# A change to a kernel

A Trainium2 kernel in raw Bass. Each change is traced through the code before it is run; then its result is given, and at the end why.

## The inputs

From the reference program:

~~~python
D_MODEL = 1024
BATCH = 1
SEQ = 1024
DEPTH = 1
DEC_BATCH = 1
DEC_SEQ = 64
PAST_LEN = 2048
CHUNK = 64
D_RNN = 1024
N_RNN_HEADS = 16
RNN_BLOCK = D_RNN // N_RNN_HEADS
CONV_W = 4
LRU_C = 8.0
N_HEADS = 16
HEAD_DIM = 64
D_ATTN = N_HEADS * HEAD_DIM
Q_BLOCK = 128
N_GROUPS = 4
EXPERTS_PER_GROUP = 8
N_EXPERTS = N_GROUPS * EXPERTS_PER_GROUP
TOP_K = 2
D_EXPERT = 512
MOE_BLOCK = 128
EPS = 1e-6
NEG_INF = -1e30
D_IN = 2 * D_RNN + 3 * D_ATTN + N_HEADS + 2 * D_MODEL
SPLIT_POINTS = (D_RNN, 2 * D_RNN, 2 * D_RNN + D_ATTN, 2 * D_RNN + 2 * D_ATTN, 2 * D_RNN + 3 * D_ATTN,
                2 * D_RNN + 3 * D_ATTN + N_HEADS, 2 * D_RNN + 3 * D_ATTN + N_HEADS + D_MODEL)
kernel_name = "hawk_fox_hier_moe_stream_step"
~~~

The reference program's inputs, by name, type and shape:

~~~text
x_prompt: float32 [1, 1024, 1024]
x_sample: float32 [1, 64, 1024]
cache_k: float32 [1, 1, 2048, 16, 64]
cache_v: float32 [1, 1, 2048, 16, 64]
cache_logf: float32 [1, 1, 2048, 16]
state_conv: float32 [1, 1, 3, 1024]
state_rglru: float32 [1, 1, 1024]
norm1_g: float32 [1, 1024]
w_in: float32 [1, 1024, 7184]
conv_w: float32 [1, 4, 1024]
conv_b: float32 [1, 1024]
w_a: float32 [1, 16, 64, 64]
b_a: float32 [1, 1024]
w_x: float32 [1, 16, 64, 64]
b_x: float32 [1, 1024]
lru_lambda: float32 [1, 1024]
b_f: float32 [1, 16]
q_norm_g: float32 [1, 64]
k_norm_g: float32 [1, 64]
w_rnn_out: float32 [1, 1024, 1024]
w_attn_out: float32 [1, 1024, 1024]
w_o: float32 [1, 1024, 1024]
norm2_g: float32 [1, 1024]
w_route_group: float32 [1, 1024, 4]
b_route_group: float32 [1, 4]
w_route_expert: float32 [1, 1024, 32]
b_route_expert: float32 [1, 32]
w_gate_e: float32 [1, 32, 1024, 512]
w_up_e: float32 [1, 32, 1024, 512]
w_down_e: float32 [1, 32, 512, 1024]
~~~

## The kernel

This version passes the check below. Parts that the changes do not touch are left out, as marked.

~~~python
import concourse.bass as bass
from concourse import mybir
from contextlib import ExitStack
F32 = mybir.dt.float32
F32R = mybir.dt.float32r
BF16 = mybir.dt.bfloat16
I32 = mybir.dt.int32
U32 = mybir.dt.uint32
ALU = mybir.AluOpType
ACT = mybir.ActivationFunctionType
X_AXIS = mybir.AxisListType.X
P = 128
D = 1024
KT = D // P
T_PROMPT, T_SAMPLE, PAST = 1024, 64, 2048
# ... lines 16 to 20 left out
BANK = 512
# ... lines 22 to 25 left out
HEADS, HD = 16, 64
# ... lines 27 to 29 left out
GROUPS, PER_GROUP = 4, 8
EXPERTS = GROUPS * PER_GROUP
F_EXP = 512
FT = F_EXP // P
TOP_K = 2
CAP = 96
OVER_MAX = TOP_K * T_ALL // CAP
BLOCKS_MAX = (EXPERTS + OVER_MAX + 1) // 2 * 2
SLOTS = BLOCKS_MAX * CAP
# ... lines 39 to 47 left out
class Chain:
    def __init__(self, eng, sem, base=0):
        self.eng, self.sem, self.base, self.n = eng, sem, base, 0
    def __call__(self, ins, tell=None):
# ... lines 52 to 54 left out
        if tell is not None:
# ... lines 56 to 58 left out
def alone(eng, g):
    eng.sem_inc(g.apart, 1)
# ... lines 61 to 67 left out
def log1p_steps(nc, chain, out, z, s, s2, acc):
    v = nc.vector
    chain(v.tensor_scalar(s, z, 2.0, None, ALU.add))
# ... lines 71 to 73 left out
    chain(v.tensor_scalar(acc, s2, 1.0 / 17.0, 1.0 / 15.0, ALU.mult, ALU.add))
    for k in (13, 11, 9, 7, 5, 3, 1):
        chain(v.tensor_tensor(acc, acc, s2, ALU.mult))
        chain(v.tensor_scalar(acc, acc, 1.0 / k, None, ALU.add))
    chain(v.scalar_tensor_tensor(out, acc, 2.0, s, ALU.mult, ALU.mult))
LOG1P_STEPS = 5 + 14 + 1
def normalize(nc, g):
    with ExitStack() as ctx:
        sb = lambda name, shape, dt=F32: ctx.enter_context(nc.sbuf_tensor(name, shape, dt))
# ... lines 83 to 100 left out
        with nc.Block() as block:
# ... lines 102 to 117 left out
            def _(act):
                def round_tile(t):
                    act.wait_ge(xT_taken, t + 1)
                    nc.scalar.copy(g.xh[:, :, t * P:(t + 1) * P], scaled[:, t % 2, :, :]).then_inc(xh_ready, 1)
# ... lines 122 to 136 left out
            def _(pool):
# ... lines 138 to 144 left out
                chain(nc.gpsimd.affine_select(out=g.before[:, :], in_=g.ones[:, :], compare_op=ALU.is_gt, fill=0.0,
# ... lines 146 to 166 left out
            def _(dve):
# ... lines 168 to 178 left out
                for t in range(NT):
                    dve.wait_ge(sq_ready, t + 1)
                    chain(nc.vector.tensor_scalar(rstd[:, t:t + 1], ss[:, t:t + 1], 1.0 / D, EPS, ALU.mult, ALU.add))
# ... lines 182 to 193 left out
def forget_gates(nc, g):
    with ExitStack() as ctx:
        sb = lambda name, shape, dt=F32: ctx.enter_context(nc.sbuf_tensor(name, shape, dt))
# ... lines 197 to 215 left out
        with nc.Block() as block:
# ... lines 217 to 264 left out
            def _(act):
                act.wait_ge(f_loaded, 48)
                nc.scalar.copy(wf_parts[0][:, :, :], w_f[:, :, :]).then_inc(wf_rounded, 1)
                act.wait_ge(fT_ready, 1)
                nc.scalar.copy(f_T[:, :], new_ps[:, 0:T_PAD]).then_inc(fT_taken, 1)
                for n in range(3):
                    act.wait_ge(g.w_loaded[n], 16)
                    nc.scalar.copy(g.w_parts[0][:, :, n * P:(n + 1) * P], g.w_raw[n % 2][:, :, :]).then_inc(g.w_rounded, 1)
                act.wait_ge(e_asked, 1)
                nc.scalar.activation(e[:, :], e[:, :], ACT.Exp).then_inc(e_ready, 1)
                nc.scalar.copy(c_parts[:, 2, :], ones_row[:, 0:T_PROMPT]).then_inc(c_split, 1)
                act.wait_ge(sums_ready, 1)
                nc.scalar.copy(c_parts[:, 0, :], neg_c_p[:, :]).then_inc(c_split, 1)
                nc.scalar.copy(cs_parts[:, 0, :], neg_c_s[:, :]).then_inc(c_split, 1)
            @block.vector
            def _(dve):
# ... lines 281 to 286 left out
                chain(v.tensor_tensor(z[:, 0:F].rearrange("p (t h) -> p t h", h=HEADS),
                                      f_ps[:, 0:F].rearrange("p (t h) -> p t h", h=HEADS),
                                      b_f[:, :].unsqueeze(1).to_broadcast([P, NT, HEADS]), ALU.add))
# ... lines 290 to 308 left out
def recurrent(nc, g):
    GATE_UNITS = 2 * len(CHUNKS)
    Y_CLEARS = 3
    Y_ROWS = (SLOTS - (EXPERTS - 1) * CAP) // (KT * Y_CLEARS)
    assert Y_ROWS <= P and Y_ROWS * Y_CLEARS * KT == SLOTS - (EXPERTS - 1) * CAP
    with ExitStack() as ctx:
        sb = lambda name, shape, dt=F32: ctx.enter_context(nc.sbuf_tensor(name, shape, dt))
# ... lines 316 to 321 left out
        H = CONV_W - 1
# ... lines 323 to 342 left out
        with nc.Block() as block:
# ... lines 344 to 380 left out
            def _(pool):
                nc.gpsimd.memset(zrows[:, :], 0.0).then_inc(zrows_ready, 1)
                pool.wait_ge(zrows_ready, 1)
                with pool.Fori(0, KT) as c:
                    pool.wait_ge(ux_ready, c + 1)
                    alone(pool, g)
                    for j in range(Y_CLEARS):
                        pool.dma_start(g.slot_y[bass.ds(c * (Y_CLEARS * Y_ROWS) + ((EXPERTS - 1) * CAP + j * Y_ROWS), Y_ROWS), :],
# ... lines 389 to 427 left out
            def _(act):
                def round_x(c):
                    act.wait_ge(x_loaded, c * 16 + 16)
                    nc.scalar.copy(wx_split[0][:, :, :], w_x[:, :, :]).then_inc(x_rounded, 1)
                def round_g(c):
                    act.wait_ge(g_loaded, c * 16 + 16)
                    nc.scalar.copy(wg_split[0][:, :, :], w_g[:, :, :]).then_inc(g_rounded, 1)
                def step(c, more):
# ... lines 436 to 438 left out
                    chain(nc.scalar.copy(conv_in[:, H:H + 2 * THIRD].rearrange("p (j t) -> p j t", t=THIRD), ux_ps[:, 0:2, 0:THIRD]))
                    chain(nc.scalar.copy(conv_in[:, H + 2 * THIRD:H + T_PROMPT], ux_ps[:, 2, 0:T_PROMPT - 2 * THIRD]))
                    chain(nc.scalar.copy(conv_in[:, 2 * H + T_PROMPT:], ux_ps[:, 2, T_PROMPT - 2 * THIRD:T_ALL - 2 * THIRD]))
                    for j in range(H):
                        at = H + T_PROMPT + j
                        chain(nc.scalar.copy(conv_in[:, at:at + 1], vec(V_HIST + j)), conv_ready if j == H - 1 else None)
                    if more:
                        round_x(c + 1)
                    else:
                        act.wait_ge(g.gate_loaded, KT * 16 + 16)
                        nc.scalar.copy(wx_split[0][:, :, :], w_x[:, :, :]).then_inc(g.gate_rounded, 1)
# ... lines 450 to 477 left out
            def _(dve):
# ... lines 479 to 489 left out
                def step(c, more):
# ... lines 491 to 494 left out
                    for dst, n, src in parts:
                        chain(v.tensor_scalar(u_sb[:, dst:dst + n], conv_in[:, src + H:src + H + n], vec(V_CONV + H),
                                              vec(V_CONVB), ALU.mult, ALU.add))
                    for j in range(H):
                        for dst, n, src in parts:
                            chain(v.scalar_tensor_tensor(u_sb[:, dst:dst + n], conv_in[:, src + j:src + j + n],
                                                         vec(V_CONV + j), u_sb[:, dst:dst + n], ALU.mult, ALU.add))
# ... lines 502 to 513 left out
                    chain(v.scalar_tensor_tensor(v_sb[:, :], v_sb[:, :], 1.0, th_sb[:, :], ALU.add, ALU.mult), var_ready)
# ... lines 515 to 518 left out
                    chain(v.tensor_tensor_scan(h_sb[:, 0:T_PROMPT], a_sb[:, 0:T_PROMPT], i_sb[:, 0:T_PROMPT], 0.0,
                                               ALU.mult, ALU.add))
                    chain(v.tensor_tensor_scan(h_sb[:, T_PROMPT:T_ALL], a_sb[:, T_PROMPT:T_ALL], i_sb[:, T_PROMPT:T_ALL],
                                               vec(V_H0), ALU.mult, ALU.add))
                    for n, at in enumerate((T_PROMPT - 1, T_ALL - 1)):
                        chain(v.tensor_copy(tails[:, 2 * H + n, bass.ds(c, 1)], h_sb[:, at:at + 1]))
# ... lines 525 to 537 left out
def project(nc, g, sems, call, branch, w_out, gate_col, add, tag):
    with ExitStack() as ctx:
        sb = lambda name, shape, dt=F32: ctx.enter_context(nc.sbuf_tensor(tag + name, shape, dt))
# ... lines 541 to 549 left out
        before = call * KT
# ... lines 551 to 556 left out
        with nc.Block() as block:
            @block.sync
            def _(sp):
# ... lines 560 to 565 left out
                for k in range(KT):
                    if k == 2 * (1 - call):
                        sp.wait_ge(g_split, before + 1)
                        load_p(0)
                    sp.dma_start(b_raw[:, k, :], branch[k]).then_inc(b_loaded[load_of(k)], 16)
                with sp.Fori(0, KT - 1) as c:
                    sp.wait_ge(p_split, before + c + 1)
                    alone(sp, g)
                    load_g(c + 1)
                    sp.wait_ge(g_split, before + c + 2)
# ... lines 576 to 581 left out
            def _(pe):
# ... lines 583 to 591 left out
                def gate(c):
                    pe.wait_ge(g_split, before + c + 1)
                    pe.wait_ge(sig_ready, before + c + 1)
                    one_product(gate_ps, wg_split, (g.xh, g.xl)).then_inc(gate_ready, 1)
                def proj(c):
                    pe.wait_ge(p_split, before + c + 1)
                    pe.wait_ge(proj_taken, before + c + 1)
                    for k in range(KT):
                        pe.wait_ge(b_split, before + k + 1)
# ... lines 601 to 611 left out
            def _(act):
                def round_g(c):
                    act.wait_ge(g_loaded, (before + c) * 16 + 16)
                    nc.scalar.copy(wg_split[0][:, :, :], w_raw[:, :, :]).then_inc(g_rounded, 1)
                def round_p(c):
                    act.wait_ge(p_loaded, (before + c) * 16 + 16)
                    nc.scalar.copy(wp_split[0][:, :, :], w_raw[:, :, :]).then_inc(p_rounded, 1)
                def step(c, more):
                    act.wait_ge(gate_ready, before + c + 1)
                    act.wait_ge(b_split, before + KT)
                    act.wait_ge(proj_taken, before + c + 1)
                    nc.scalar.activation(thirds(sig[:, :]), gate_ps[:, :, 0:THIRD], ACT.Sigmoid).then_inc(sig_ready, 1)
                    if more:
                        round_g(c + 1)
                        act.wait_ge(proj_ready, before + c + 1)
                        round_p(c + 1)
                    elif call == 0:
                        act.wait_ge(g.x_loaded, 16)
                        nc.scalar.copy(wg_split[0][:, :, :], w_raw[:, :, :]).then_inc(g.x_rounded, 1)
                if call == 0:
                    round_g(0)
                for k in range(KT):
# ... lines 634 to 636 left out
                    nc.scalar.copy(b_parts[0][:, k, :], b_raw[:, k, :]).then_inc(b_rounded, 1)
# ... lines 638 to 641 left out
            def _(dve):
                v = nc.vector
                def rest_g(c):
                    dve.wait_ge(g_rounded, before + c + 1)
                    v.tensor_tensor(wg_split[1][:, :, :], w_raw[:, :, :], wg_split[0][:, :, :], ALU.subtract).then_inc(g_split, 1)
                def rest_p(c):
                    dve.wait_ge(p_rounded, before + c + 1)
                    v.tensor_tensor(wp_split[1][:, :, :], w_raw[:, :, :], wp_split[0][:, :, :], ALU.subtract).then_inc(p_split, 1)
                V_STEPS = 2 if add else 1
                def step(c, more):
# ... lines 652 to 657 left out
                    dve.wait_ge(proj_ready, before + c + 1)
                    dve.wait_ge(sig_ready, before + c + 2)
                    m = g.mT[:, bass.ds(c, 1), 0:T_WIDE].rearrange("p o t -> p (o t)")
                    if add:
                        chain(v.tensor_tensor(thirds(sig[:, :]), thirds(sig[:, :]), proj_ps[:, :, 0:THIRD], ALU.mult))
                        chain(v.tensor_tensor(m, m, sig[:, :], ALU.add), proj_taken)
# ... lines 664 to 670 left out
                for k in range(KT):
                    if k == 2 * (1 - call):
                        rest_p(0)
                    dve.wait_ge(b_rounded, before + k + 1)
# ... lines 675 to 678 left out
def attend(nc, g):
# ... lines 680 to 724 left out
    with ExitStack() as ctx:
        sb = lambda name, shape, dt=F32: ctx.enter_context(nc.sbuf_tensor(name, shape, dt))
# ... lines 727 to 733 left out
        high = sb("qk_high", [P, 2, 2, T_PROMPT], F32R)
        cross = sb("qk_cross", [P, 2, 2, T_PROMPT], F32R)
        q_s, k_s = sb("q_s", [P, P]), sb("k_s", [P, T_SAMPLE])
        which, c_past, c_tail = sb("which", [4, P], F32R), sb("c_past", [4, PAST], F32R), sb("c_tail", [4, T_SAMPLE], F32R)
# ... lines 738 to 769 left out
        high_ready, cross_ready, copy_ready = ([sem(f"{n}_ready{h}") for h in range(2)] for n in ("high", "cross", "copy"))
# ... lines 771 to 778 left out
        with nc.Block() as block:
# ... lines 780 to 837 left out
            def _(pool):
                po = nc.gpsimd
                def load_c(p, h):
                    pool.dma_start(high[HD:HD + 3, h, 1, :], g.c_rows[bass.ds(p * 2 + h, 1)].rearrange("o r t -> (o r) t"))\
                        .then_inc(c_loaded[h], 16)
                def load_c_stream(p):
                    for r in range(2):
                        src = g.c_stream[r, bass.ds(p * 2, 2), :]
                        pool.dma_start(c_past[2 * r:2 * r + 2, :], src[:, 0:PAST]).then_inc(cs_loaded, 16)
                        pool.dma_start(c_tail[2 * r:2 * r + 2, :], src[:, PAST:]).then_inc(cs_loaded, 16)
# ... lines 848 to 860 left out
                def copy_high(p, h, c):
# ... lines 862 to 864 left out
                    po.tensor_copy(cross[0:HD, h, 0, cols], high[0:HD, h, 0, cols]).then_inc(copy_ready[h], 1)
# ... lines 866 to 872 left out
                pool.dma_start(g.which[:, :].rearrange("r c -> (r c)").unsqueeze(0), high[0:1, 1, 1, 0:BANK]).then_inc(which_stored, 16)
# ... lines 874 to 925 left out
            def _(pe):
# ... lines 927 to 945 left out
                def max_chunk(n):
# ... lines 947 to 950 left out
                    last = te.matmul(max_ps[:, 0:w], high[0:HD + 2, h, 0, t * P:(t + 1) * P], high[0:HD + 2, h, 1, c0:c0 + w],
# ... lines 952 to 977 left out
                def step(i, ahead):
# ... lines 979 to 984 left out
                    def score(s):
# ... lines 986 to 1000 left out
                        te.matmul(out[:, 0:q1 - q0], high[0:HD + 3, h, 1, j * P:(j + 1) * P], high[0:HD + 3, h, 0, q0:q1],
# ... lines 1002 to 1140 left out
            def _(act):
                sc = nc.scalar
                def take_tile(p, t, acc, first=False):
                    act.wait_ge(qkv_ready, p * NT + t + 1)
                    alone(act, g)
                    sc.copy(v_next[:, t, :], acc[:, 2 * P:QKV]).then_inc(tile_taken, 1)
                    sc.copy(qk_sb[:, t, :, :], acc[:, 0:2 * P].rearrange("p (n d) -> p n d", n=4)).then_inc(tile_taken, 1)
# ... lines 1148 to 1152 left out
                    sc.activation(squares[:, :, :], qk_sb[:, t, :, :], ACT.Square).then_inc(squared, 1)
                def round_w(p, n):
                    act.wait_ge(w_loaded[n], p * 16 + 16)
                    alone(act, g)
                    sc.copy(w_parts[0][:, :, n * P:(n + 1) * P], w_raw[n % 2][:, :, :]).then_inc(w_rounded, 1)
                def root(p, half):
# ... lines 1159 to 1161 left out
                    sc.activation(rstd[:, t0:t1, :], rstd[:, t0:t1, :], ACT.Sqrt).then_inc(rstd_ready, 1)
                def take_qk(h, b, bank):
                    cols = slice(2 * b * P, (2 * b + 2) * P)
                    by_z = turn_ps[0:HD, bank, :].rearrange("p (n z c) -> p z n c", n=2, z=2)
                    sc.copy(high[0:HD, h, :, cols].rearrange("p z (n c) -> p z n c", n=2), by_z).then_inc(chain_a, 1)
                    sc.copy(cross[HD:P, h, 1, cols].rearrange("p (n c) -> p n c", n=2), by_z[:, 1, :, :]).then_inc(high_ready[h], 1)
                def take_rows(u, bank):
                    h, c = UNITS[u]
                    sc.copy(high[HD:HD + 3, h, 0, c * BANK:(c + 1) * BANK], turn_ps[HD:HD + 3, bank, :]).then_inc(rows_ready, 1)
                act.wait_ge(chain_g, 10)
                sc.copy(high[0:1, 1, 1, 0:BANK], out_T[0:1, 0:BANK]).then_inc(ones_ready, 1)
                for h in range(2):
                    ones = sc.copy(high[HD:HD + 3, h, 0, :].rearrange("p (t c) -> p t c", c=P),
# ... lines 1175 to 1195 left out
                def step(i, ahead, more):
                    use = TURNS if ahead else TURNS_LAST
                    def exp(s):
# ... lines 1199 to 1204 left out
                        sc.activation(probsT[s % 2][:, 0:q1 - q0], st_ps[s % 2][:, 0:q1 - q0], ACT.Exp).then_inc(exp_ready, 1)
# ... lines 1206 to 1210 left out
                    def fill(item):
# ... lines 1212 to 1220 left out
                        elif what == "qs":
                            bank = await_turn(item)
                            for h in range(2):
                                sc.copy(q_s[rows_of(h), rows_of(h)], turn_ps[rows_of(h), bank, 0:HD]).then_inc(chain_a, 1)
                            sc.copy(k_s[:, :], turn_ps[:, bank, P:P + T_SAMPLE]).then_inc(qs_ready, 1)
# ... lines 1226 to 1228 left out
                        elif what == "past":
                            bank = await_turn(item)
                            sc.copy(kT_past[:, n * BANK:(n + 1) * BANK], turn_ps[:, bank, :]).then_inc(turn_taken[bank], 1)
                        elif what == "ss":
# ... lines 1233 to 1236 left out
                            sc.activation(probs_s[n][:, 0:w], turn_ps[:, bank, 0:w], ACT.Exp, bias=neg_max[:, n:n + 1],
# ... lines 1238 to 1241 left out
                        elif what == "root":
                            root(i + 1, n)
                            sc.activation(warm[:, n:n + 1], g.ident[:, 0:1], ACT.Exp).then_inc(chain_a, 1)
                        elif what == "w" and more:
                            round_w(i + 2, n)
                        elif what == "sp":
                            bank = await_turn(item)
                            rows, w = (P, BANK) if n < TAIL else (T_SAMPLE, P)
                            sc.copy(turned_s[n][0:rows, 0:w], turn_ps[0:rows, bank, 0:w]).then_inc(sp_ready, 1)
# ... lines 1251 to 1253 left out
                            if n == TAIL:
                                act.wait_ge(scale_asked, i + 1)
                                alone(act, g)
                                sc.activation(scale[:, :], neg_max[:, 0:NP], ACT.Exp, bias=neg_max[:, NP:NP + 1], scale=-1.0)\
                                    .then_inc(scale_ready, 1)
                    x = 0
                    sc.activation(warm[:, 2:3], g.ident[:, 0:1], ACT.Exp).then_inc(chain_a, 1)
# ... lines 1261 to 1287 left out
            def _(dve):
# ... lines 1289 to 1306 left out
                def mean(chain, p, half):
# ... lines 1308 to 1310 left out
                    chain(v.tensor_scalar(rstd[:, t0:t1, :], rstd[:, t0:t1, :], 1.0 / HD, EPS, ALU.mult, ALU.add))
# ... lines 1312 to 1319 left out
                def take_cross(p, h, b, bank):
# ... lines 1321 to 1325 left out
                    for z in range(2):
                        into = slice(HD, P) if z == 0 else slice(0, HD)
                        v.tensor_tensor(halves(cross[into, h, z, cols]), by_z[:, z, :, :], halves(high[0:HD, h, z, cols]),
                                        ALU.subtract).then_inc(cross_ready[h], 1)
                def maximum(i, n):
                    u, t, c0 = MAXES[n]
                    w = min(BANK, (t + 1) * P - c0)
                    taken = n if i is None else max_count(i, n)
# ... lines 1334 to 1360 left out
                def step(i, ahead):
                    use = TURNS if ahead else TURNS_LAST
                    chain = Chain(dve, chain_v, i * V_STEPS + V_FIRST)
                    def take_out(n):
# ... lines 1365 to 1374 left out
                        into = out_T[mine, c * BANK + n0:c * BANK + n1]
                        chain(v.reciprocal(into, out_ps[u % 2][other, n0:n1]))
                        chain(v.tensor_tensor(into, out_ps[u % 2][mine, n0:n1], into, ALU.mult), out_taken if q == OUTS - 1 else None)
# ... lines 1378 to 1382 left out
                    def fill(item):
# ... lines 1384 to 1413 left out
                        elif what == "sum":
# ... lines 1415 to 1421 left out
                            for c in range(1, NP):
                                chain(v.scalar_tensor_tensor(o_s, o_part[:, c, :], scale[:, c:c + 1], o_s, ALU.mult, ALU.add),
# ... lines 1424 to 1447 left out
class RouteTables:
    def __init__(self, nc, ctx):
        OVER = BLOCKS_MAX - EXPERTS
        sb = lambda name, shape, dt=F32: ctx.enter_context(nc.sbuf_tensor("t_" + name, shape, dt))
        self.bias = sb("bias", [P, GROUPS + EXPERTS])
        self.counting, self.numbers = sb("counting_i", [P, CAP], I32), sb("numbers_i", [P, NT], I32)
# ... lines 1454 to 1456 left out
        self.ones_e = sb("ones_e", [P, EXPERTS])
def merge(nc, g, x1, xn2, logits, tables):
    R = GROUPS + EXPERTS
    with ExitStack() as ctx:
        sb = lambda name, shape, dt=F32: ctx.enter_context(nc.sbuf_tensor("m_" + name, shape, dt))
# ... lines 1462 to 1468 left out
        turned_sb = [raw[:, 0, :].rearrange("p (k t) -> p k t", k=KT) for raw in w_raw]
# ... lines 1470 to 1485 left out
        with nc.Block() as block:
            @block.sync
            def _(sp):
# ... lines 1489 to 1496 left out
                sp.dma_start(tables.bias[:, GROUPS:], row(g.b_route_expert[0]).to_broadcast([P, EXPERTS])).then_inc(r_loaded, 16)
# ... lines 1498 to 1556 left out
            def _(act):
                sc = nc.scalar
                chain = Chain(act, chain_a)
                def take(t):
# ... lines 1561 to 1563 left out
                    chain(sc.copy(turned_sb[t % 2][:, :, :], turn_ps[:, :, :]), turn_taken)
                def round_m(t):
                    if t >= 2:
                        act.wait_ge(prod_ready, t - 1)
                    sc.copy(m_parts[t % 2][0][:, :, 0:rows(t)], g.mT[:, :, t * P:t * P + rows(t)]).then_inc(m_rounded, 1)
                round_m(0)
                for n in range(W_PARTS):
                    act.wait_ge(w_loaded[n % 2], 16 * (n // 2 + 1))
                    sc.copy(w_o[0][:, ks_of(n), :], w_raw[n % 2][:, :, :]).then_inc(w_rounded, 1)
                round_m(1)
                for t in range(NT):
# ... lines 1575 to 1579 left out
                    chain(sc.activation(xn2[:, t, :], x1[:, t, :], ACT.Square, accum_out=ss[:, t:t + 1]), sq_ready)
                    act.wait_ge(mean_ready, t + 1)
                    chain(sc.activation(ss[:, t:t + 1], ss[:, t:t + 1], ACT.Sqrt), rstd_ready)
                    take(t)
            @block.vector
            def _(dve):
# ... lines 1586 to 1600 left out
                chain(v.tensor_scalar(tables.down4[:, :], tables.ramp[:, 0:GROUPS], -1.0, float(GROUPS), ALU.mult, ALU.add))
                chain(v.tensor_scalar(tables.down8[:, :], tables.ramp[:, 0:PER_GROUP], -1.0, float(PER_GROUP), ALU.mult, ALU.add))
                chain(v.tensor_scalar(tables.steps[:, :], tables.ramp[:, 1:BLOCKS_MAX - EXPERTS + 1], float(CAP), None, ALU.mult))
                for t in range(NT):
                    dve.wait_ge(prod_ready, t + 1)
                    n = rows(t)
                    chain(v.tensor_tensor(x1[0:n, t, :], x1[0:n, t, :], prod[0:n, t % 2, :], ALU.add), x1_ready)
# ... lines 1608 to 1610 left out
                    chain(v.tensor_scalar(ss[:, t:t + 1], ss[:, t:t + 1], 1.0 / D, EPS, ALU.mult, ALU.add))
# ... lines 1612 to 1617 left out
                chain(v.tensor_tensor(logits[:, :, :], logits[:, :, :], tables.bias[:, :].unsqueeze(1).to_broadcast([P, NT, R]), ALU.add))
def route(nc, g, w, s, tables, logits, gates, slots, passes, expert_of, tokens):
    OVER = BLOCKS_MAX - EXPERTS
    WIDE = tokens.shape[1]
    with ExitStack() as ctx:
        sb = lambda name, shape, dt=F32: ctx.enter_context(nc.sbuf_tensor("q_" + name, shape, dt))
        ramp, number, steps, ones_e = tables.ramp, tables.number, tables.steps, tables.ones_e
        down4, down8 = tables.down4, tables.down8
        resume, after_or_at = sb("resume", [P, EXPERTS, NT]), sb("after_or_at", [P, P])
# ... lines 1627 to 1634 left out
        both, run = sb("both", [P, EXPERTS, NT]), sb("run", [P, EXPERTS, NT])
        weighed = sb("weighed", [P, NT, EXPERTS])
        over, over_end, over_start = sb("over", [P, EXPERTS]), sb("over_end", [P, EXPERTS]), sb("over_start", [P, EXPERTS])
        compared = sb("compared", [P, EXPERTS, OVER])
        rank, expert, start, times, block_of, slot_f = (sb(n, [P, TOP_K, NT]) for n in
                                                        ("rank", "expert", "start", "times", "block_of", "slot_f"))
        ge = sb("ge", [P, TOP_K * NT, OVER])
        pass_cmp, pass_sum = sb("pass_cmp", [1, OVER // 2]), sb("pass_sum", [1, 1])
        table_f = sb("table_f", [1, BLOCKS_MAX])
# ... lines 1644 to 1649 left out
        W = NT * EXPERTS
        with nc.Block() as block:
            @block.sync
            def _(sp):
                for c in range(PIECES):
                    w.load(sp, g, c, 0)
# ... lines 1656 to 1664 left out
            def _(act):
# ... lines 1666 to 1669 left out
                for c in range(RING):
                    act.wait_ge(w.loaded[c], 16)
                    nc.scalar.copy(s.w_hi[c][:, :], w.raw[c][:, :]).then_inc(s.wh_ready, 1)
            @block.tensor
            def _(pe):
# ... lines 1675 to 1678 left out
                nc.tensor.matmul(counts_ps[:, 1, 0:EXPERTS], g.ones[:, :], run[:, :, NT - 1], start=True, stop=True).then_inc(counts_ready, 1)
# ... lines 1680 to 1685 left out
            def _(dve):
                v, chain = nc.vector, Chain(dve, chain_v)
                tt, ts = v.tensor_tensor, v.tensor_scalar
                wide = lambda ap: ap.unsqueeze(1).to_broadcast([P, NT, EXPERTS])
# ... lines 1690 to 1694 left out
                chain(tt(after_or_at[:, :], g.before[:, :], g.ones[:, :], ALU.subtract))
# ... lines 1696 to 1704 left out
                chain(v.scalar_tensor_tensor(wide8[:, :, :], pick[0][:, :, :], NEG, inner[:, :, :], ALU.mult, ALU.add))
# ... lines 1706 to 1712 left out
                chain(tt(both[:, :, :].rearrange("p e t -> p t e"), flat[0], flat[1], ALU.add))
# ... lines 1714 to 1716 left out
                chain(v.tensor_tensor_scan(whole(run[:, :, :]), whole(resume[:, :, :]), whole(both[:, :, :]), 0.0,
                                           ALU.mult, ALU.add), both_ready)
                chain(tt(s3[:, :], s3[:, :], s1[:, :], ALU.subtract), exp_asked)
                for n in range(TOP_K):
                    chain(tt(weighed[:, :, :], flat[n], wide(ramp[:, 0:EXPERTS]), ALU.mult))
                    chain(v.reduce_sum(expert[:, n, :], weighed[:, :, :], axis=X_AXIS))
                dve.wait_ge(counts_ready, 1)
                ranks = counts_ps[:, 0, 0:W].rearrange("p (e t) -> p t e", t=NT)
                chain(tt(compared[:, :, :], counts_ps[:, 1, 0:EXPERTS].unsqueeze(2).to_broadcast([P, EXPERTS, OVER]),
                         steps[:, :].unsqueeze(1).to_broadcast([P, EXPERTS, OVER]), ALU.is_gt))
                chain(v.reduce_sum(over[:, :], compared[:, :, :], axis=X_AXIS))
                chain(v.tensor_tensor_scan(over_end[:, :], ones_e[:, :], over[:, :], 0.0, ALU.mult, ALU.add))
# ... lines 1729 to 1737 left out
                chain(v.scalar_tensor_tensor(two(rank), two(times), -float(CAP), two(rank), ALU.mult, ALU.add))
                chain(tt(two(block_of), two(start), two(times), ALU.add))
                chain(tt(two(block_of), two(block_of), two(expert), ALU.subtract))
                chain(ts(two(block_of), two(block_of), float(EXPERTS - 1), None, ALU.add))
                chain(ts(two(slot_f), two(times), 1.0, None, ALU.min))
                chain(tt(two(block_of), two(block_of), two(slot_f), ALU.mult))
                chain(tt(two(block_of), two(block_of), two(expert), ALU.add))
                both_of = number_of[:, :, :, :].rearrange("p s t b -> p (s t) b")
                chain(tt(row_of[:, :, :], two(rank).unsqueeze(2).to_broadcast([P, TOP_K * NT, CAP]),
                         ramp[:, :].unsqueeze(1).to_broadcast([P, TOP_K * NT, CAP]), ALU.is_equal))
                chain(tt(both_of, two(block_of).unsqueeze(2).to_broadcast([P, TOP_K * NT, WIDE]),
                         ramp[:, 0:WIDE].unsqueeze(1).to_broadcast([P, TOP_K * NT, WIDE]), ALU.is_equal))
                for n in range(TOP_K):
                    chain(tt(number_of[:, n, :, :], number_of[:, n, :, :].bitcast(F32),
                             number[:, :].unsqueeze(2).to_broadcast([P, NT, WIDE]), ALU.mult),
                          rows_ready if n == TOP_K - 1 else None)
                chain(v.scalar_tensor_tensor(two(slot_f), two(block_of), float(CAP), two(rank), ALU.mult, ALU.add))
                chain(v.tensor_copy(slots[:, :, :], slot_f[:, :, :]))
                dve.wait_ge(exp_ready, 2)
                chain(v.reduce_sum(s4[:, :], wide4[:, :, :], axis=X_AXIS))
                chain(v.reciprocal(s4[:, :], s4[:, :]))
                chain(ts(s1[:, :], s3[:, :], 1.0, None, ALU.add))
                chain(v.reciprocal(s1[:, :], s1[:, :]))
                dve.wait_ge(tokens_ready, 1)
                chain(v.tensor_copy(s.token[:, :], tokens_ps[:, 0:1]), first_ready)
                chain(v.tensor_copy(tokens[:, :], tokens_ps[:, :]))
# ... lines 1764 to 1770 stand in the diff
                         ramp[0:1, 0:OVER].unsqueeze(2).to_broadcast([1, OVER, EXPERTS]), ALU.is_le))
                chain(v.reduce_sum(table_f[:, EXPERTS:], by_block, axis=X_AXIS))
                chain(ts(table_f[:, :], table_f[:, :], float(EXPERTS - 1), None, ALU.min))
                chain(v.tensor_copy(expert_of[:, :], table_f[:, :]))
                chain(tt(gates[:, 0, :], s1[:, :], s4[:, :], ALU.mult))
                chain(tt(gates[:, 1, :], gates[:, 0, :], s3[:, :], ALU.mult))
                for c in range(RING):
                    dve.wait_ge(s.wh_ready, c + 1)
                    tt(s.w_lo[c][:, :], w.raw[c][:, :], s.w_hi[c][:, :], ALU.subtract).then_inc(s.wl_ready, 1)
PIECES, PIECE, RING = 6, 2048, 3
class ExpertWeights:
# ... lines 1782 to 1795 stand in the diff
        self.xb, self.token = sb("x", [CAP, D]), sb("token", [CAP, 1], U32)
        self.w_hi, self.w_lo = ([sb(f"w_{part}{u}", [P, PIECE], F32R) for u in range(RING)] for part in ("hi", "lo"))
        self.x_loaded, self.wh_ready, self.wl_ready = g.sem("e_x_loaded"), g.sem("e_wh_ready"), g.sem("e_wl_ready")
def experts(nc, g, w, s, passes, expert_of, tokens, x1, gates, slots):
    with ExitStack() as ctx:
        sb = lambda name, shape, dt=F32: ctx.enter_context(nc.sbuf_tensor("e_" + name, shape, dt))
        xb, token, w_hi, w_lo = s.xb, s.token, s.w_hi, s.w_lo
        x_hi, x_lo = sb("xT_hi", [P, KT, CAP], F32R), sb("xT_lo", [P, KT, CAP], F32R)
        act_sb, h_sb = sb("act", [CAP, F_EXP]), sb("h", [CAP, F_EXP])
        h_hi, h_lo = sb("hT_hi", [P, FT, CAP], F32R), sb("hT_lo", [P, FT, CAP], F32R)
        y_sb = sb("y", [CAP, D])
        got = [sb(f"got{t}", [P, D]) for t in range(NT)]
        late, early, g_1 = (sb(name, [P, NT]) for name in ("late", "early", "g_1"))
        s_f, g_f = sb("s_f", [P, TOP_K, NT]), sb("g_f", [P, TOP_K, NT])
        order = sb("order", [P, TOP_K, NT], U32)
        rows = lambda t: T_SAMPLE if t == PT else P
        xT_ps = ctx.enter_context(nc.psum_tensor("e_xT_ps", [P, 2, BANK], F32))
        hT_ps = ctx.enter_context(nc.psum_tensor("e_hT_ps", [P, BANK], F32))
        gate_ps = ctx.enter_context(nc.psum_tensor("e_gate_ps", [CAP, F_EXP], F32))
        up_ps = ctx.enter_context(nc.psum_tensor("e_up_ps", [CAP, F_EXP], F32))
        y_ps = ctx.enter_context(nc.psum_tensor("e_y_ps", [CAP, D], F32))
        sem = lambda name: g.sem("e_" + name)
        x_turned, xh_ready, xl_ready = sem("x_turned"), sem("xh_ready"), sem("xl_ready")
        x_loaded, wh_ready, wl_ready, w_used = s.x_loaded, s.wh_ready, s.wl_ready, sem("w_used")
        act_ready, h_ready, h_turned = sem("act_ready"), sem("h_ready"), sem("h_turned")
        hh_ready, hl_ready, y_kept, y_stored = sem("hh_ready"), sem("hl_ready"), sem("y_kept"), sem("y_stored")
        gathered = [sem(f"gathered{t}") for t in range(NT)]
        ordered, chain_s, summed, out_stored = sem("ordered"), sem("chain_s"), sem("summed"), sem("out_stored")
        limits = dict(min_val=EXPERTS // 2, max_val=BLOCKS_MAX // 2)
        x_view = lambda t: t[:, :, :].rearrange("p (a k) c -> p a (k c)", a=2)
        h_view = lambda t: t[:, :, :].rearrange("p f c -> p (f c)")
        with nc.Block() as block:
            @block.sync
            def _(sp):
                def load_in(e, split):
                    for c in range(4):
                        sp.wait_ge(wh_ready, split + c + 1)
                        sp.wait_ge(wl_ready, split + c + 1)
                        alone(sp, g)
                        w.load(sp, g, c, e)
                def load_down(e, ready):
                    for c in range(4, PIECES):
                        sp.wait_ge(wh_ready, ready[c - 4])
                        sp.wait_ge(wl_ready, ready[c - 4])
                        alone(sp, g)
                        w.load(sp, g, c, e)
                expert = lambda at: sp.value_load(expert_of[0:1, bass.ds(at, 1)], min_val=0, max_val=EXPERTS - 1)
                n = sp.value_load(passes[0:1, 0:1], **limits)
                load_in(expert(1), 0)
# ... lines 1845 to 1851 stand in the diff
                    sp.dma_start(out, x1[0:rows(t), t, :]).then_inc(out_stored, 16)
                sp.wait_ge(out_stored, 16 * NT)
            @block.gpsimd
            def _(pool):
                def gather_x(b, taken):
                    nc.gpsimd.tensor_copy(token[:, :], tokens[:, bass.ds(b, 1)]).then_inc(g.taken, 1)
                    pool.wait_ge(g.taken, taken)
                    alone(pool, g)
                    pool.indirect_dma_start(out=xb[:, :], out_offset=None, in_=g.normed[:, :],
                                            in_offset=bass.IndirectOffsetOnAxis(ap=token[:, 0:1], axis=0)).then_inc(x_loaded, 16)
                n = pool.value_load(passes[0:1, 0:1], **limits)
                with pool.Fori(0, n * 2) as i:
                    pool.wait_ge(x_turned, i + 1)
                    alone(pool, g)
                    gather_x(i + 1, i + (g.taken_was + 1))
                pool.wait_ge(x_loaded, n * 32 + 16)
                alone(pool, g)
                def collect(pick, t):
                    pool.indirect_dma_start(out=got[t][0:rows(t), :], out_offset=None, in_=g.slot_y[:, :],
                                            in_offset=bass.IndirectOffsetOnAxis(ap=order[0:rows(t), pick, t:t + 1], axis=0))\
                        .then_inc(gathered[t], 16)
                pool.wait_ge(ordered, 1)
                pool.wait_ge(y_stored, n * 32 + 16)
                alone(pool, g)
# ... lines 1876 to 1883 left out
            def _(pe):
# ... lines 1885 to 1898 left out
                def piece(c, u, at):
                    pe.wait_ge(wh_ready, at + 1)
                    pe.wait_ge(wl_ready, at + 1)
                    alone(pe, g)
                    for r in range(4):
# ... lines 1904 to 1910 left out
                        last = product(nc, out, parts, (w_hi[u][:, cols], w_lo[u][:, cols]), k == 0, k == last_k)
                    last.then_inc(w_used, 1)
                def inner(b, later):
# ... lines 1914 to 1919 left out
                    piece(0, 0, b * PIECES)
                    if later:
                        turn_h(b - 1)
                    piece(1, 1, b * PIECES + 1)
                    piece(2, 2, b * PIECES + 2)
                    piece(3, 0, b * PIECES + 3)
                def outer(b, u, at):
                    pe.wait_ge(hh_ready, b + 1)
                    pe.wait_ge(hl_ready, b + 1)
                    alone(pe, g)
                    pe.wait_ge(y_kept, b + 1)
                    alone(pe, g)
                    piece(4, u, at)
                    piece(5, u + 1, at + 1)
                n = pe.value_load(passes[0:1, 0:1], **limits)
                pe.sem_inc(y_kept, 1)
                pe.sem_inc(w_used, RING)
                turn_x(0)
                inner(0, False)
                turn_x(1)
                pe.wait_ge(w_used, RING + 4)
                pe.sem_inc(w_used, 2)
                with pe.Fori(0, n * 2 - 1) as i:
                    inner(i + 1, True)
                    turn_x(i + 2)
                    outer(i, 1, i * PIECES + PIECES + 4)
                turn_h(n * 2 - 1)
                outer(n * 2 - 1, 0, n * (2 * PIECES))
            @block.scalar
            def _(act):
                sc = nc.scalar
                def high(c, u, b, at):
                    act.wait_ge(w.loaded[c], b * 16 + 16)
                    act.wait_ge(w_used, at + 1)
                    alone(act, g)
                    sc.copy(w_hi[u][:, :], w.raw[c][:, :]).then_inc(wh_ready, 1)
                def high_x(b):
                    act.wait_ge(x_turned, b + 1)
                    sc.copy(x_view(x_hi), xT_ps[:, :, 0:4 * CAP]).then_inc(xh_ready, 1)
                def high_h(b):
                    act.wait_ge(h_turned, b + 1)
                    sc.copy(h_view(h_hi), hT_ps[:, 0:FT * CAP]).then_inc(hh_ready, 1)
                def silu(b):
                    act.wait_ge(w_used, b * PIECES + RING + 2)
                    sc.activation(act_sb[:, :], gate_ps[:, :], ACT.Silu).then_inc(act_ready, 1)
                def keep_y(b, used):
                    act.wait_ge(w_used, used + RING)
                    act.wait_ge(y_stored, b * 16 + 32)
                    alone(act, g)
                    sc.copy(y_sb[:, :], y_ps[:, :]).then_inc(y_kept, 1)
                def store_y(b):
                    act.wait_ge(y_kept, b + 2)
                    alone(act, g)
                    act.dma_start(g.slot_y[bass.ds(b * CAP, CAP), :], y_sb[:, :]).then_inc(y_stored, 16)
                def step(b, later):
                    at = b * PIECES
                    high(0, 0, b, at)
                    high(1, 1, b, at + 1)
                    high(2, 2, b, at + 2)
                    if later:
                        keep_y(b - 2, at)
                    high_h(b - 1)
                    high(3, 0, b, at + 3)
                    silu(b)
                    if later:
                        store_y(b - 2)
                    high(4, 1, b - 1, at + 4)
                    high(5, 2, b - 1, at + 5)
                    high_x(b + 1)
                n = act.value_load(passes[0:1, 0:1], **limits)
                act.sem_inc(y_stored, 32)
                high_x(0)
                high(3, 0, 0, 3)
                silu(0)
                high_x(1)
                act.wait_ge(wh_ready, 4)
                act.sem_inc(wh_ready, 2)
# ... lines 1997 to 2006 stand in the diff
                act.wait_ge(y_stored, n * 32 + 32)
                alone(act, g)
            @block.vector
            def _(dve):
                v = nc.vector
                def low(c, u, at):
                    dve.wait_ge(wh_ready, at + 1)
                    dve.wait_ge(w_used, at + 1)
                    alone(dve, g)
                    v.tensor_tensor(w_lo[u][:, :], w.raw[c][:, :], w_hi[u][:, :], ALU.subtract).then_inc(wl_ready, 1)
                def low_x(b):
                    dve.wait_ge(xh_ready, b + 1)
                    v.tensor_tensor(x_view(x_lo), xT_ps[:, :, 0:4 * CAP], x_view(x_hi), ALU.subtract).then_inc(xl_ready, 1)
                def low_h(b):
                    dve.wait_ge(hh_ready, b + 1)
                    v.tensor_tensor(h_view(h_lo), hT_ps[:, 0:FT * CAP], h_view(h_hi), ALU.subtract).then_inc(hl_ready, 1)
                def hidden(b):
                    dve.wait_ge(act_ready, b + 1)
                    dve.wait_ge(w_used, b * PIECES + RING + 4)
                    alone(dve, g)
                    v.tensor_tensor(h_sb[:, :], act_sb[:, :], up_ps[:, :], ALU.mult).then_inc(h_ready, 1)
                n = dve.value_load(passes[0:1, 0:1], **limits)
                chain = Chain(dve, chain_s)
                low_x(0)
                low(3, 0, 3)
                hidden(0)
                low_x(1)
                dve.wait_ge(wl_ready, 4)
                dve.sem_inc(wl_ready, 2)
                with dve.Fori(0, n * 2 - 1) as i:
                    at = i * PIECES + PIECES
                    low(0, 0, at)
                    low(1, 1, at + 1)
                    low(2, 2, at + 2)
                    low_h(i)
                    low(3, 0, at + 3)
                    low(4, 1, at + 4)
# ... lines 2044 to 2051 stand in the diff
                for pick, swapped, kept in ((0, late, early), (1, early, late)):
                    chain(v.tensor_tensor(order[:, pick, :], s_f[:, 0, :], s_f[:, 1, :], ALU.max if pick else ALU.min),
                          ordered if pick else None)
                    chain(v.tensor_tensor(g_f[:, pick, :], gates[:, 0, :], kept[:, :], ALU.mult))
                    chain(v.tensor_tensor(g_1[:, :], gates[:, 1, :], swapped[:, :], ALU.mult))
                    chain(v.tensor_tensor(g_f[:, pick, :], g_f[:, pick, :], g_1[:, :], ALU.add))
                low_h(n * 2 - 1)
                for pick in range(TOP_K):
                    for t in range(NT):
                        dve.wait_ge(gathered[t], 16 * pick + 16)
                        if pick:
                            dve.wait_ge(summed, t + 1)
                        v.scalar_tensor_tensor(x1[0:rows(t), t, :], got[t][0:rows(t), :], g_f[0:rows(t), pick, t:t + 1],
                                               x1[0:rows(t), t, :], ALU.mult, ALU.add).then_inc(summed, 1)
def back(nc, g, mixed):
    with ExitStack() as ctx:
# ... lines 2068 to 2074 stand in the diff
            with nc.sbuf_tensor("xn2", [P, NT, D], F32) as xn2:
                merge(nc, g, x1, xn2, logits, tables)
            mixed.close()
            with ExitStack() as weights:
                w = ExpertWeights(nc, g, weights)
                s = ExpertParts(nc, g, weights)
                route(nc, g, w, s, tables, logits, gates, slots, passes, expert_of, tokens)
                experts(nc, g, w, s, passes, expert_of, tokens, x1, gates, slots)
_INS = ["x_prompt", "x_sample", "cache_k", "cache_v", "cache_logf", "state_conv", "state_rglru", "norm1_g", "w_in",
        "conv_w", "conv_b", "w_a", "b_a", "w_x", "b_x", "lru_lambda", "b_f", "q_norm_g", "k_norm_g", "w_rnn_out",
        "w_attn_out", "w_o", "norm2_g", "w_route_group", "b_route_group", "w_route_expert", "b_route_expert",
        "w_gate_e", "w_up_e", "w_down_e"]
_OUTS = [("out_y_p", (1, T_PROMPT, D)), ("out_y_s", (1, T_SAMPLE, D)),
         ("out_k_p", (1, 1, T_PROMPT, HEADS, HD)), ("out_v_p", (1, 1, T_PROMPT, HEADS, HD)),
         ("out_lf_p", (1, 1, T_PROMPT, HEADS)), ("out_conv_p", (1, 1, CONV_W - 1, D)), ("out_h_p", (1, 1, D)),
         ("out_k_s", (1, 1, T_SAMPLE, HEADS, HD)), ("out_v_s", (1, 1, T_SAMPLE, HEADS, HD)),
         ("out_lf_s", (1, 1, T_SAMPLE, HEADS)), ("out_conv_s", (1, 1, CONV_W - 1, D)), ("out_h_s", (1, 1, D))]
class Shared:
    pass
def layer(nc, ctx, a):
    g = Shared()
    (g.x_prompt, g.x_sample, g.cache_k, g.cache_v, g.cache_logf, g.state_conv, g.state_rglru, g.norm1_g, g.w_in,
     g.conv_w, g.conv_b, g.w_a, g.b_a, g.w_x, g.b_x, g.lru_lambda, g.b_f, g.q_norm_g, g.k_norm_g, g.w_rnn_out,
     g.w_attn_out, g.w_o, g.norm2_g, g.w_route_group, g.b_route_group, g.w_route_expert, g.b_route_expert,
# ... lines 2099 to 2101 left out
    sb = lambda name, shape, dt=F32: ctx.enter_context(nc.sbuf_tensor(name, shape, dt))
# ... lines 2103 to 2119 left out
    g.c_stream = nc.dram_tensor("c_stream", [2, HEADS, KV_SAMPLE], F32R, kind="Internal").ap()
    g.which = nc.dram_tensor("which_rows", [4, P], F32R, kind="Internal").ap()
    g.ident, g.ones, g.before = sb("ident", [P, P]), sb("ones", [P, P]), sb("before", [P, P])
# ... lines 2123 to 2155 left out
    with g.right:
        back(nc, g, mixed)
# ... lines 2158 to 2172 left out
~~~

## The check

Each version is built for the chip and then run in the instruction-level simulator with its race detector on. The run must end, and the outputs must be finite and agree with the reference within bounds. A version can fail by a data race, a semaphore race, a deadlock, NaN or inf, wrong values, a read of memory that it has not written, or a refusal by the build. The simulator fills memory that was never written with NaN and refuses most reads of bytes that still belong to an earlier tile.

## Change 1, to the kernel above

~~~diff
--- before.py
+++ after.py
@@ -1764,7 +1764,8 @@
                 chain(ts(pass_cmp[:, :], ramp[0:1, 0:OVER // 2], 2.0, None, ALU.mult))
                 chain(tt(pass_cmp[:, :], over_end[0:1, EXPERTS - 1:EXPERTS].to_broadcast([1, OVER // 2]), pass_cmp[:, :], ALU.is_gt))
                 chain(v.reduce_sum(pass_sum[:, :], pass_cmp[:, :], axis=X_AXIS))
-                chain(ts(passes[:, :], pass_sum[:, :], float(EXPERTS // 2), None, ALU.add))
+                for back in range(2):
+                    chain(ts(passes[:, back:back + 1], pass_sum[:, :], float(EXPERTS // 2 - back), None, ALU.add))
                 chain(v.tensor_copy(table_f[:, 0:EXPERTS], ramp[0:1, 0:EXPERTS]))
                 by_block = compared[0:1, :, :].rearrange("p e o -> p (e o)").rearrange("p (o e) -> p o e", e=EXPERTS)
                 chain(tt(by_block, over_end[0:1, :].unsqueeze(1).to_broadcast([1, OVER, EXPERTS]),
@@ -1782,14 +1783,15 @@
     def __init__(self, nc, g, ctx):
         self.raw = [ctx.enter_context(nc.sbuf_tensor(f"e_raw{c}", [P, PIECE], F32)) for c in range(PIECES)]
         self.loaded = [g.sem(f"e_loaded{c}") for c in range(PIECES)]
-    def load(self, sp, g, c, e):
+    def load(self, sp, g, c, e, into=None):
+        into = c if into is None else into
         half = slice(c % 2 * 2, c % 2 * 2 + 2)
         if c < 4:
             w = (g.w_gate_e, g.w_up_e)[c // 2]
             src = w[0, bass.ds(e, 1)].rearrange("o (a p b) n -> p (o a) (b n)", p=P, b=2)[:, half, :]
         else:
             src = g.w_down_e[0, bass.ds(e, 1)].rearrange("o (a p) n -> p (o a) n", p=P)[:, half, :]
-        sp.dma_start(self.raw[c][:, :].rearrange("p (a n) -> p a n", a=2), src).then_inc(self.loaded[c], 16)
+        sp.dma_start(self.raw[into][:, :].rearrange("p (a n) -> p a n", a=2), src).then_inc(self.loaded[into], 16)
 class ExpertParts:
     def __init__(self, nc, g, ctx):
         sb = lambda name, shape, dt=F32: ctx.enter_context(nc.sbuf_tensor("e_" + name, shape, dt))
@@ -1845,7 +1847,13 @@
                 with sp.Fori(0, n * 2 - 2) as i:
                     load_in(expert(i + 2), i * PIECES + PIECES)
                     load_down(expert(i + 1), (i * PIECES + PIECES + 5, i * PIECES + PIECES + 6))
-                load_down(expert(n * 2 - 1), (n * (2 * PIECES), n * (2 * PIECES)))
+                last = expert(n * 2 - 1)
+                before = sp.value_load(passes[0:1, 1:2], min_val=EXPERTS // 2 - 1, max_val=BLOCKS_MAX // 2 - 1)
+                for u in range(2):
+                    sp.wait_ge(wh_ready, before * (2 * PIECES) + (PIECES + 1 + u))
+                    sp.wait_ge(wl_ready, before * (2 * PIECES) + (PIECES + 1 + u))
+                    alone(sp, g)
+                    w.load(sp, g, 4 + u, last, u)
                 for t in range(NT):
                     sp.wait_ge(summed, NT + t + 1)
                     out = g.out_y_s[0] if t == PT else g.out_y_p[0, t * P:(t + 1) * P, :]
@@ -1997,10 +2005,10 @@
                 step(1, False)
                 with act.Fori(0, n * 2 - 2) as i:
                     step(i + 2, True)
-                high(4, 0, n * 2 - 1, n * (2 * PIECES))
-                high(5, 1, n * 2 - 1, n * (2 * PIECES) + 1)
+                high(0, 0, n * 2, n * (2 * PIECES))
+                high(1, 1, n * 2, n * (2 * PIECES) + 1)
+                high_h(n * 2 - 1)
                 keep_y(n * 2 - 2, n * (2 * PIECES))
-                high_h(n * 2 - 1)
                 store_y(n * 2 - 2)
                 keep_y(n * 2 - 1, n * (2 * PIECES) + 2)
                 store_y(n * 2 - 1)
@@ -2044,8 +2052,8 @@
                     low(5, 2, at + 5)
                     hidden(i + 1)
                     low_x(i + 2)
-                low(4, 0, n * (2 * PIECES))
-                low(5, 1, n * (2 * PIECES) + 1)
+                low(0, 0, n * (2 * PIECES))
+                low(1, 1, n * (2 * PIECES) + 1)
                 chain(v.tensor_copy(s_f[:, :, :], slots[:, :, :]))
                 chain(v.tensor_tensor(late[:, :], s_f[:, 0, :], s_f[:, 1, :], ALU.is_gt))
                 chain(v.tensor_scalar(early[:, :], late[:, :], -1.0, 1.0, ALU.mult, ALU.add))
@@ -2068,7 +2076,7 @@
         sb = lambda name, shape, dt=F32: ctx.enter_context(nc.sbuf_tensor(name, shape, dt))
         x1 = sb("x1", [P, NT, D])
         gates, slots = sb("gates", [P, TOP_K, NT]), sb("slots", [P, TOP_K, NT], U32)
-        passes, expert_of = sb("passes", [1, 1], I32), sb("expert_of", [1, BLOCKS_MAX], I32)
+        passes, expert_of = sb("passes", [1, 2], I32), sb("expert_of", [1, BLOCKS_MAX], I32)
         tokens = sb("tokens", [CAP, BLOCKS_MAX + 2], U32)
         with nc.sbuf_tensor("logits", [P, NT, GROUPS + EXPERTS], F32) as logits, ExitStack() as kept:
             tables = RouteTables(nc, kept)
~~~

### Trace

1. Hunks in order.
 - Hunk 1: `passes` gets two columns, `pass_sum + 16` and `pass_sum + 15`, by two `chain(ts(...))` calls.
 - Hunk 2: `load` takes `into`, which picks the buffer `raw[into]` and the semaphore `loaded[into]`. The source and `half` still follow `c`.
 - Hunk 3: on SP, the final down weights go to `raw[0]` and `raw[1]`, after waits on `wh_ready` and `wl_ready` built from `before`.
 - Hunk 4: on ACT, the tail uses `high(0, 0, n * 2, ..)` and `high(1, 1, ..)`, and `high_h(n * 2 - 1)` moves ahead of `keep_y(n * 2 - 2, ..)`.
 - Hunk 5: on DVE, the tail uses `low(0, 0, ..)` and `low(1, 1, ..)`.
 - Hunk 6: `passes` becomes [1, 2] I32.

2. Hunk 1: are both columns written before they are read? `back` 0 gives sum+16 = n and `back` 1 gives sum+15 = n-1. Both sit on DVE in `route`, whose block comes before `experts`. The loop name `back` is local to `route`, which does not use the function `back`. The chain gains one link. Its waits on other engines are named tells in the printed lines, and `experts` builds its own `Chain` on `chain_s`. The body of `Chain` is left out. OVER_MAX = 2*1088//96 = 22 and BLOCKS_MAX = 54, so n runs from 16 to 27 and n-1 from 15 to 26, inside the new `min_val` and `max_val`. The int32 output of `ts` is the form that the old line used. Four more bytes in one partition row are a small growth.

3. Hunk 2: default calls. `w.load(sp, g, c, 0)` in `route` and the calls in `load_in` and `load_down` leave `into` as `c`, hence no change. With c = 4 and into = 0, `half` is 0:2 of `w_down_e`. With c = 5 and into = 1 it is 2:4. All raw buffers are [P, PIECE], so the destination view has the same shape.

4. Hunk 3: the `wh_ready` count. `route` gives 3, `high(3, 0, 0, 3)` gives 4, and `sem_inc` gives 6. `step(1)` gives 7 for piece 0, 8 for piece 1, and so on up to 12. In general `step(b)` makes 6b+1 for piece 0 and 6b+2 for piece 1. The last step, b = 2n-1, makes 12n-5 and 12n-4. SP waits for (n-1)*12 + 7 + u = 12n-5+u. With n = 16 these are 187 and 188, and step 31 makes 6*31+1 = 187 and 188. They match exactly.

5. The `wl_ready` count. `route` gives 3, `low(3, 0, 3)` gives 4, and the increment gives 6. Trip i makes 6i+7 for piece 0. The last trip, i = 2n-2, makes 12n-5, then 12n-4. So both readers of `raw[0]` (the copy in `high` and the subtract in `low`) have completed for block 2n-1 when SP issues the overwrite, and `raw[1]` likewise. PE reads only `w_hi` and `w_lo`.

6. Could the new DMA overtake an earlier load of `raw[0]`? The last trip of SP's loop, i = 2n-3, loads block 2n-1 into `raw[0]` as load number 2n. `high(0, 0, 2n-1, ..)` waits for `loaded[0]` at 32n before it makes `wh_ready` 12n-5. That load has therefore landed in full, and no two DMAs in flight share `loaded[0]`. The new one brings it to 32n+16, which is what `high(0, 0, n * 2, ..)` asks: 2n*16+16. `loaded[1]` runs the same. The full multiple of 16 is reached, as the Trainium skill's DMA page demands for landed data.

7. What of `loaded[4]` and `loaded[5]`, which lose a load? Loads are block 0 in `route` plus blocks 1 to 2n-2 in SP's loop, 2n-1 in all. The highest wait comes from `step(2n-1)`, `high(4, 1, 2n-2, ..)`: (2n-2)*16+16 = 16(2n-1). It is met exactly, and no later wait is printed.

8. Registers and names on SP. `last` and `before` are plain `value_load` results, and `before` shadows nothing in `experts`. The wait form of a value times 12 plus a constant is the form used in `n * (2 * PIECES) + 1`.

9. Hunk 4: `w_used`. It starts at 3, `inner(0)` brings it to 7, and the increment gives 9. Each PE trip adds 6, so after trip 2n-2 it is 12n+3. Inside that trip, `inner(2n-1)` ends at 12n+1, piece 4 in slot 1 gives 12n+2, and piece 5 in slot 2 gives 12n+3. `high(0, 0, 2n, 12n)` waits for 12n+1: slot 0, last used by piece 3, is free. `high(1, 1, 2n, 12n+1)` waits for 12n+2: slot 1 is free. PE's final `outer(n * 2 - 1, 0, n * (2 * PIECES))` reads slots 0 and 1 at `wh_ready` 12n+1 and 12n+2, which those two copies produce from 12n.

10. Does the moved `high_h(2n-1)` overwrite `h_hi` while `outer(2n-2)` still reads it? Formerly `keep_y(2n-2, 12n)` stood before it and waited for `w_used` 12n+3. Now ACT has seen only 12n+2, so piece 5 of block 2n-2 is not covered by a `w_used` wait. What remains is `act.wait_ge(h_turned, b + 1)`, here 2n. PE issues `turn_h(n * 2 - 1)` after the loop, hence after that piece 5. The Trainium skill's TensorE page states that matmuls start and complete in program order, and a PE transpose is a matmul, so `h_turned` 2n implies that piece 5 finished. The body of `turn_h` is left out, but the value it must produce is fixed by the wait. `x_hi` shows the same reliance: before `high_x(b + 1)`, ACT has waited for `w_used` 6b+6 at most, while piece 3 of `inner(b)` makes 6b+7. `turn_x` is also left out, so a little doubt about the detector stays. `low_h(2n-1)` writes `h_lo` after `hh_ready`, which follows `h_turned`.

11. Can the new order deadlock? `high_h(2n-1)` needs `turn_h(2n-1)`, which follows `outer(2n-2)` on PE. That `outer` waits for `y_kept` 2n-1, produced by `keep_y(2n-3)` in `step(2n-1)`, for `hh_ready` 2n-1 from `high_h(2n-2)` in the same step, and for pieces 4 and 5 from that step. None needs `keep_y(2n-2)`. `turn_h(2n-1)` needs `hidden(2n-1)`, in DVE's last trip, fed by `silu(2n-1)`. Then `keep_y(2n-2)` finds `w_used` 12n+3 and `y_stored` 32n (32 plus 2n-2 stores) met. PE's last `outer` gets `y_kept` 2n after it. SP's new waits need only early parts of the last step and trip. No cycle appears.

12. PSUM: `y_ps`, read by `keep_y(2n-2)`, is next written only after `y_kept` 2n. `hT_ps` has its own bank, is read by `high_h` and `low_h`, and is not rewritten afterwards.

13. Hunk 5: `low(0, 0, 12n)` waits for `wh_ready` 12n+1 and `w_used` 12n+1, and reads `raw[0]` and `w_hi[0]`. The DMA landed before the ACT copy behind that `wh_ready`. `low(1, 1, 12n+1)` matches too. `wl_ready` goes from 12n to 12n+2, as `piece` expects.

14. Weighing: every count meets its wait and the data in slots 0 and 1 are the right halves. The riskiest access is the write of `h_hi` by the moved `high_h(n * 2 - 1)`, closed by `act.wait_ge(h_turned, b + 1)` together with PE's in-order completion. The early overwrite of `raw[0]` is closed by the 12n-5 waits. The forecast is that the version passes, with a data race on `h_hi` as the residual risk.

Verdict before the run: it passes the check (chance of passing: 88 in 100).

### Result

The version passed the check. It also gave the right result on a Trainium2 chip.

## Why change 1 passed

A near version failed with a semaphore race:

~~~text
SemaphoreRace: Activation (I-8910) waits for semaphore $131 e_loaded4 >= 496, which can be met by SP (I-8294) (incremented it to 496) and also by SP (I-8348) (incremented it to 512): on hardware the wait may pass after either.
~~~

From that version to this one:

~~~diff
--- before.py
+++ after.py
@@ -1785,4 +1785,5 @@
         self.loaded = [g.sem(f"e_loaded{c}") for c in range(PIECES)]
     def load(self, sp, g, c, e, into=None):
+        into = c if into is None else into
         half = slice(c % 2 * 2, c % 2 * 2 + 2)
         if c < 4:
@@ -1791,5 +1792,5 @@
         else:
             src = g.w_down_e[0, bass.ds(e, 1)].rearrange("o (a p) n -> p (o a) n", p=P)[:, half, :]
-        sp.dma_start(self.raw[c if into is None else into][:, :].rearrange("p (a n) -> p a n", a=2), src).then_inc(self.loaded[c], 16)
+        sp.dma_start(self.raw[into][:, :].rearrange("p (a n) -> p a n", a=2), src).then_inc(self.loaded[into], 16)
 class ExpertParts:
     def __init__(self, nc, g, ctx):
@@ -1956,9 +1957,9 @@
             def _(act):
                 sc = nc.scalar
-                def high(c, u, b, at, raw=None):
+                def high(c, u, b, at):
                     act.wait_ge(w.loaded[c], b * 16 + 16)
                     act.wait_ge(w_used, at + 1)
                     alone(act, g)
-                    sc.copy(w_hi[u][:, :], w.raw[c if raw is None else raw][:, :]).then_inc(wh_ready, 1)
+                    sc.copy(w_hi[u][:, :], w.raw[c][:, :]).then_inc(wh_ready, 1)
                 def high_x(b):
                     act.wait_ge(x_turned, b + 1)
@@ -2005,6 +2006,6 @@
                 with act.Fori(0, n * 2 - 2) as i:
                     step(i + 2, True)
-                high(4, 0, n * 2 - 1, n * (2 * PIECES), raw=0)
-                high(5, 1, n * 2 - 1, n * (2 * PIECES) + 1, raw=1)
+                high(0, 0, n * 2, n * (2 * PIECES))
+                high(1, 1, n * 2, n * (2 * PIECES) + 1)
                 high_h(n * 2 - 1)
                 keep_y(n * 2 - 2, n * (2 * PIECES))
~~~

The place where it could most easily break is the early issue of the final down weights. SP starts them once piece 0 or piece 1 of the last block is rounded and subtracted: `before * (2 * PIECES) + (PIECES + 1 + u)`, with n = 16 the values 187 and 188. At that point ACT may still be ahead of `high(4, 1, b - 1, at + 4)` of its last step, which waits for `loaded[4]` at 30·16+16 = 496.

The near version incremented `self.loaded[c]`, so the new load raised `e_loaded4` to 512 with nothing ordering it after that wait or after the increments that the wait counts. The message names this: the wait for 496 can be met by the increment to 496 or by the one to 512. Its SP instructions are likely the loop's last load of piece 4 and the new tail load.

Here `.then_inc(self.loaded[into], 16)` moves the increment to `loaded[0]` and `loaded[1]`. ACT's waits for 512 on those come before the copies that make `wh_ready` 187 and 188, for which SP waits. The new loads then give 528, the value that `high(0, 0, n * 2, ...)` and `high(1, 1, n * 2, ...)` ask for. The rule is in the message; the DMA page adds that two DMAs in flight on one semaphore can satisfy a wait early. `loaded[4]` stops at 496.

The trace in hindsight. The forecast was right. Step 6 decided it: `high(0, 0, 2n-1, ..)` passes its wait at 32n before SP may issue the next load on that semaphore. Step 7 adds that `loaded[4]` ends at 16(2n-1), 496 for n = 16, the value in the near version's message. Step 2 left the body of `Chain` open and step 10 the bodies of `turn_h` and `turn_x`. The run settles the doubt kept in steps 10 and 14: the detector accepts the moved `high_h(n * 2 - 1)`, with `w_used` 12n+2 and `h_turned` 2n seen. The trace did not say that increments left on `loaded[4]` would race.

To carry over. When a prefetch is redirected into another buffer and issued earlier, check which semaphore its completion raises, and that the DMA is ordered after every lower wait on that semaphore, or after the increments which that wait counts.
